# A change to a kernel

A Trainium2 kernel in raw Bass. Each change is traced through the code before it is run; then its result is given, and at the end why.

## The inputs

From the reference program:

~~~python
D_MODEL = 2048
BATCH = 1
SEQ = 256
DEPTH = 1
N_META = 16
CHUNK = 64
HG_CHUNK = 16
LEAD_PAD = CHUNK - N_META
EPS = 1e-6
NEG = -1e30
LB_FLOOR = 1e-30
HG_HEADS = 4
HG_KDIM = 128
HG_VDIM = 128
HG_KEY = HG_HEADS * HG_KDIM
HG_WIDTH = HG_HEADS * HG_VDIM
ML_HEADS = 4
ML_QK = 64
ML_V = 128
ML_QK_W = ML_HEADS * ML_QK
ML_WIDTH = ML_HEADS * ML_V
GATE_CAP = 15.0
SSM_HEADS = 16
SSM_HEADDIM = 64
SSM_WIDTH = SSM_HEADS * SSM_HEADDIM
SSM_STATE = 128
SSM_GROUPS = 4
SSM_BC = SSM_GROUPS * SSM_STATE
CONV_W = 4
CONV_CH = SSM_WIDTH + 2 * SSM_BC
D_MIX = HG_WIDTH + ML_WIDTH + SSM_WIDTH
IN_SPLITS = (HG_KEY, HG_KEY, HG_WIDTH, HG_WIDTH,
             ML_QK_W, ML_QK_W, ML_WIDTH, ML_WIDTH, ML_HEADS, ML_HEADS,
             SSM_WIDTH, CONV_CH, SSM_HEADS)
D_IN = sum(IN_SPLITS)
N_GROUPS_MOE = 4
EXPERTS_PER_GROUP = 8
N_EXPERTS = N_GROUPS_MOE * EXPERTS_PER_GROUP
TOP_K = 2
D_EXPERT = 512
MOE_BLOCK = 128
kernel_name = 'hymba_hgrn2_mlstm_ssd_hmoe'
~~~

The reference program's inputs, by name, type and shape:

~~~text
x: float32 [1, 256, 2048]
meta_tokens: float32 [16, 2048]
hg_lb_logits: float32 [1, 512]
norm_mix_w: float32 [1, 2048]
w_in: float32 [1, 2048, 6680]
hg_norm_w: float32 [1, 512]
ml_b_i: float32 [1, 4]
ml_b_f: float32 [1, 4]
ml_norm_w: float32 [1, 512]
ssm_conv_w: float32 [1, 4, 2048]
ssm_conv_b: float32 [1, 2048]
ssm_dt_bias: float32 [1, 16]
ssm_a_log: float32 [1, 16]
ssm_d: float32 [1, 16]
ssm_norm_w: float32 [1, 1024]
w_out: float32 [1, 2048, 2048]
norm_ffn_w: float32 [1, 2048]
moe_w_group: float32 [1, 2048, 4]
moe_b_group: float32 [1, 4]
moe_w_router: float32 [1, 4, 2048, 8]
moe_b_router: float32 [1, 4, 8]
moe_w1: float32 [1, 32, 2048, 512]
moe_w3: float32 [1, 32, 2048, 512]
moe_w2: float32 [1, 32, 512, 2048]
final_norm_w: float32 [2048]
~~~

## The kernel

This version passes the check below. Parts that the changes do not touch are left out, as marked.

~~~python
import numpy as np
import concourse.bass as bass
from concourse import mybir
from contextlib import ExitStack
class Steps:
    def __init__(self, eng, sem):
        self.eng, self.sem, self.n, self.reg, self.per = eng, sem, 0, None, 0
    def link(self, ins):
        ins.then_inc(self.sem, 1)
        self.n += 1
        self.eng.wait_ge(self.sem, self.n if self.reg is None else self.reg * self.per + self.n)
    def enter(self, reg, per):
        self.reg, self.per, self.before = reg, per, self.n
# ... lines 14 to 17 left out
def hymba_moe_layer(nc, x, meta_tokens, hg_lb_logits, norm_mix_w, w_in, hg_norm_w, ml_b_i, ml_b_f,
# ... lines 19 to 27 left out
    P = 128
    D = x.shape[2]
    NM = meta_tokens.shape[0]
    SEQ = x.shape[1]
    T = NM + SEQ
    KD = D // P
# ... lines 34 to 39 left out
    CONVW = ssm_conv_w.shape[1]
# ... lines 41 to 47 left out
    NB = SEQ // CAP
    NOV = (2 * SEQ) // (CAP + 1)
    NFB = (NB - 1) * NE
    C_IF = 3584
    C_Z = C_IF + 2 * MLH
    C_DT = C_Z + 3072
    CH = 256
    IG0 = 32
    NFD = MLH + SSH
    Z0, X0, B0, C0 = 0, 8, 16, 20
    HQ, HF, HV, HG_, MQ, MK, MV, MO = 24, 28, 32, 36, 40, 42, 44, 48
    NP_ = 52
    MIXED = [HG_ + i for i in range(4)] + [MO + i for i in range(4)] + [Z0 + i for i in range(8)]
    ORDER = [(HF, 4), (HQ, 4), (HV, 4), (X0, 8), (B0, 4), (C0, 4), (MQ, 2), (MK, 2), (MV, 4), (HG_, 4), (Z0, 8), (MO, 4)]
# ... lines 62 to 68 stand in the diff
    SLOT = 4096
    NSLOT = 6
    WS0, WS1, WD = 272, 144, TL
    PW_ = WS0 + WS1 + WD
    ctx = ExitStack()
    with ctx:
        def sb(name, shape, dt=f32):
            return ctx.enter_context(nc.sbuf_tensor(name, shape, dt))
        def sem(name):
            return ctx.enter_context(nc.semaphore(name))
        RING = NSLOT * SLOT
        big = sb("big", [P, RING + 2 * KD * T + NP_ * T])
        ring = big[:, 0:RING]
        uT = big[:, RING:RING + KD * T].rearrange("p (k t) -> p k t", t=T)
        hT = big[:, RING + KD * T:RING + 2 * KD * T].rearrange("p (k t) -> p k t", t=T)
        pflat = big[:, RING + 2 * KD * T:RING + (2 * KD + NP_) * T]
        proj = pflat.rearrange("p (a t) -> p a t", t=T)
# ... lines 86 to 90 left out
        MC = P // NM
        xmeta = ring[:, 5 * SLOT:5 * SLOT + D // MC]
        vT = proj[:, 8:8 + KD, :]
# ... lines 94 to 120 left out
        W = [Wb[:, i * 4 * T:(i + 1) * 4 * T].rearrange("p (h t) -> p h t", h=4) for i in range(2)]
        sq8 = Wb.rearrange("p (h t) -> p h t", h=8)
        conv = [proj[:, Z0 + i, :] for i in range(4)]
        sqH = EPb[:, 0:4 * T].rearrange("p (h t) -> p h t", h=4)
        ident = sb("ident", [P, P])
        ones = sb("ones", [P, T])
        before = sb("before", [P, P])
        mcaus = sb("mcaus", [P, PW_])
        LV = [1, 2, 4, 8, 16, 32, 64]
# ... lines 130 to 135 left out
        par = sb("par", [P, P + 4])
# ... lines 137 to 147 left out
        dgm = EPb[:, NA * P:NA * P + NM]
        sel16 = EPb[:, NA * P + NM:NA * P + 2 * NM]
# ... lines 150 to 158 left out
        pb = [ctx.enter_context(nc.psum_tensor(f"bank{i}", [P, 512], f32)) for i in range(8)]
# ... lines 160 to 207 left out
        LH = LV + [P, 2 * P]
        NLEV = len(LH)
        LWID = [T if h <= 8 or h == 2 * P else 2 * P for h in LH]
        PAR_DMAS = 10
        HEADS_AT = [[e for e in range(SSH) if 3 + e * 12 // SSH == u] for u in range(16)]
        LEVELS_AT = [[-1, 0], [1, 2], [3, 4], [5, 6], [7, 8]]
        s = {n: sem(n) for n in (
            "iotas counted t3_ps gmax pairs ranks gmax_e ov_ready gatew_in f_done out_sem "
            "par_in routerw_in in_a in_b in_ev pool_steps "
            "ones_ready ident_ready consts act_steps conv_done params_zeroed rms_ready gate_cols_in lb_diff lb_exp "
            "alog_exp gf_ready gcols_ready li_ready fd_x fd_tanh fd_e em_t em_exp in_tile conv_acc "
            "xv_T xv_ev e_ready e_exp sq_ready sum_ready rs_ready ssm_gated hsig hg_gate hlin hln z_gate "
            "hv_T hv_ev lv_d lv_e ml_e ml_exp ml_o ml_abs ml_h "
# ... lines 221 to 227 stand in the diff
        X_IN = [sem(f"tokens_in{a}") for a in range(NA)]
        meta_in = sem("meta_in")
        ssm_rows_in = [sem(f"ssm_rows_in{j}") for j in range(3)]
        m_in = [sem(f"expert_in{j}") for j in range(4)]
        half_in = sem("half_in")
        further_in = sem("further_in")
        PASS = {"pe": ("xs_ps", "xT_ps", "h1_ps", "h3_ps", "hT_ps", "y_ps", "cb_ps"),
                "act": ("xs_ev", "h1_ev", "silu_ev", "ys_ev"),
                "dve": ("oh_ready", "wo_ready", "xT_ev", "h3_ev", "hT_ready", "wt_ev", "y_acc")}
        further = {k: sem(f"further_steps_{k}") for k in PASS}
        PER = {k: len(v) + (7 if k != "act" else 0) for k, v in PASS.items()}
        def maker(name):
            return next(k for k, v in PASS.items() if name in v)
# ... lines 241 to 265 left out
        def routing(dve, V, step):
            def bc(ap, shape):
                return ap.to_broadcast(shape)
            dve.wait_ge(s["iotas"], 1)
            dve.wait_ge(s["ss_sq"], 5 * NA)
            V.tensor_reduce(ssum[:, :].unsqueeze(2), ss2[:, :, :], AX.X, ALU.add).then_inc(s["ss_sum"], 1)
# ... lines 272 to 274 left out
            for a in range(NA):
                last = V.scalar_tensor_tensor(L[:, a, :], pb[(4, 7)[a]][:, 0:LG], rs2[:, a:a + 1],
                                              brow[:, :], ALU.mult, ALU.add)
# ... lines 278 to 290 left out
            step.link(V.tensor_reduce(e8, esel.rearrange("p a g e -> p a e g"), AX.X, ALU.add))
# ... lines 292 to 299 left out
            step.link(V.scalar_tensor_tensor(ief, bc(igf, [P, NA, 2]), float(EPG), ief, ALU.mult, ALU.add))
# ... lines 301 to 304 left out
            V.tensor_tensor(chosen, OH[:, :, 0, :], OH[:, :, 1, :], ALU.add).then_inc(s["pairs"], 1)
            dve.wait_ge(s["ranks"], NA)
            step.link(V.scalar_tensor_tensor(RK[:, :, :], pb[7][:, 0:NA * NE].rearrange("p (a e) -> p a e", a=NA), 1.0,
                                             chosen, ALU.add, ALU.mult))
        def weights(dve, V, step):
# ... lines 310 to 312 left out
            step.link(V.tensor_reduce(gsum, rt_ex[:, :, 0:GRP], AX.X, ALU.add))
            step.link(V.scalar_tensor_tensor(wden, rt_ex[:, :, GRP:GRP + 1], 1.0, gsum, ALU.add, ALU.mult))
# ... lines 315 to 319 left out
            for a in range(NA):
                last = V.scalar_tensor_tensor(WE[:, a, :], OH[:, a, 1, :], w01[:, a, 1:2], WE[:, a, :],
                                              ALU.mult, ALU.add)
            step.link(last)
        AHEAD = 4
        def further_passes(V, step, i0):
            if i0 == 0:
# ... lines 327 to 329 left out
                step.link(V.tensor_tensor_scan(O_, ones[:, 0:NFB], F_, 0.0, ALU.mult, ALU.add))
# ... lines 331 to 354 left out
        def _(sp):
# ... lines 356 to 366 left out
            for c in range(2, (NIN + NOUT) // 2):
# ... lines 368 to 373 left out
                sp.wait_ge(s["in_tile"], 2 * c - 2)
# ... lines 375 to 381 left out
            sp.wait_ge(s["in_tile"], NIN + NOUT - 2)
            sp.dma_start(eslot(2)[:, 0:SLOT], rows_of(0, 0)).then_inc(m_in[2], 16)
            sp.wait_ge(s["in_tile"], NIN + NOUT)
# ... lines 385 to 419 left out
        def _(pool):
            V = nc.gpsimd
            step = Steps(pool, s["pool_steps"])
            V.memset(ones[:, :], 1.0).then_inc(s["ones_ready"], 1)
# ... lines 424 to 429 left out
            step.link(V.tensor_tensor(selq[:, :], ident[:, 0:CAP], ident[:, CAP:2 * CAP], ALU.add))
            for q in range(2, QR):
                step.link(V.tensor_tensor(selq[:, :], selq[:, :], ident[:, q * CAP:(q + 1) * CAP], ALU.add))
            V.tensor_copy(gsel[:, 0:NFD], selq[:, 0:NFD])
            V.tensor_copy(gsel[:, IG0:IG0 + MLH], selq[:, NFD:NFD + MLH])
            V.tensor_tensor(sel16, selq[:, 0:NM], selq[:, NM:2 * NM], ALU.add).then_inc(s["selq_ready"], 1)
            pool.wait_ge(s["v_ev"], 10)
            V.memset(mcaus[:, :], 1.0)
            V.memset(mlev[:, :, :], 0.0)
            for t0, n in ((HQ, 4), (MQ, 2), (HG_, 4), (Z0, 8), (MO, 4)):
                V.memset(proj[:, t0:t0 + n, 0:NM], 0.0)
            step.link(V.memset(before[:, :], 1.0))
            V.affine_select(out=before[:, :], in_=before[:, :], compare_op=ALU.is_gt, fill=0.0, base=0,
                            pattern=[[1, P]], channel_multiplier=-1)
            for c, n in ((0, P), (WS0, P), (WS0 + WS1, TL)):
                V.affine_select(out=mcaus[:, c:c + n], in_=mcaus[:, c:c + n], compare_op=ALU.is_ge, fill=0.0,
                                base=0, pattern=[[1, n]], channel_multiplier=-1)
            for li, h in enumerate(LV):
                m = mlev[:, li, :].rearrange("p (b r h) -> p b r h", r=2, h=h)[:, :, 1, :]
                step.link(V.memset(m, 1.0))
                step.link(V.affine_select(out=m, in_=m, compare_op=ALU.is_ge, fill=0.0, base=0,
                                          pattern=[[-2 * h, P // (2 * h)], [0, h]], channel_multiplier=1))
                last = V.affine_select(out=m, in_=m, compare_op=ALU.is_ge, fill=0.0, base=h - 1,
                                       pattern=[[2 * h, P // (2 * h)], [0, h]], channel_multiplier=-1)
# ... lines 454 to 459 stand in the diff
            V.iota(io_c[:, :], pattern=[[0, NB - 1], [1, NE]], base=0, channel_multiplier=0,
                   allow_small_or_imprecise_dtypes=True)
            V.iota(io_b[:, :], pattern=[[CAP, NB - 1], [0, NE]], base=CAP, channel_multiplier=0,
                   allow_small_or_imprecise_dtypes=True).then_inc(s["iotas"], 1)
            pool.wait_ge(s["g_rows"], 1)
            pool.dma_start(rows_d[0:SSH, :], gX[MLH:NFD, :]).then_inc(s["rows_out"], 16)
            pool.dma_start(rows_d[SSH:SSH + MLH, :], gG[:, :]).then_inc(s["rows_out"], 16)
            pool.dma_start(rows_d[SSH + MLH:SSH + 2 * MLH, :], gZ[0:MLH, :]).then_inc(s["rows_out"], 16)
            pool.wait_ge(s["rows_out"], 48)
            def spread_rows(dst, r0, n):
                return pool.dma_start(dst.rearrange("p r t -> p (r t)"),
                                      rows_d[r0:r0 + n, :].rearrange("r t -> (r t)").partition_broadcast(P))
            for p in range(SSH // 2):
                if p >= 3:
                    pool.wait_ge(s["e_ready"], p - 2)
                spread_rows(ssm_rows[p % 3], 2 * p, 2).then_inc(ssm_rows_in[p % 3], 16)
                if p == 2:
# ... lines 477 to 482 stand in the diff
            step = Steps(act, s["act_steps"])
            act.sem_inc(s["in_ev"], 6)
            act.dma_start(par_rows[PM:PM + 16, :], norm_mix_w[0].rearrange("(r c) -> r c", c=P)).then_inc(s["mix_in"], 16)
            for c in range(MC):
                act.dma_start(xmeta[NM * c:NM * (c + 1), :],
                              meta_tokens[:, c * (D // MC):(c + 1) * (D // MC)]).then_inc(meta_in, 16)
            par_dmas = [(par_rows[PF:PF + 16, :], norm_ffn_w[0].rearrange("(r c) -> r c", c=P)),
                        (par_rows[PH_:PH_ + 4, :], hg_norm_w[0].rearrange("(r c) -> r c", c=P)),
                        (par_rows[PL:PL + 4, :], ml_norm_w[0].rearrange("(r c) -> r c", c=P)),
                        (par_rows[PS:PS + 8, :], ssm_norm_w[0].rearrange("(r c) -> r c", c=P)),
                        (par_rows[PW:PW + 64, :], ssm_conv_w[0].rearrange("j (r c) -> (j r) c", c=P)),
                        (par_rows[PB:PB + 16, :], ssm_conv_b[0].rearrange("(r c) -> r c", c=P)),
                        (lb_rows[0:4, :], hg_lb_logits[0].rearrange("(r c) -> r c", c=P)),
# ... lines 496 to 499 left out
            V.activation(spare[:, 0:1], epsc[:, :], ACT.Ln)
            def row_squares(a):
# ... lines 502 to 504 left out
                V.activation(junk, src, ACT.Square, accum_out=ss3[:, a:a + 1]).then_inc(s["sums_in"], 1)
            def token_rows(i):
                a, g = i // 4, i % 4
                act.wait_ge(s["v_ev"], i + 1)
                V.activation(hT[:, 4 * g:4 * g + 4, NM + a * P:NM + (a + 1) * P],
                             pb[i % 4][:, :].rearrange("p (k t) -> p k t", k=4), ACT.Copy).then_inc(s["x_ev"], 1)
            for i in range(8):
                token_rows(i)
            act.wait_ge(s["v_ev"], 10)
            for h in range(2):
                last = V.activation(hT[:, :, :].rearrange("p (c h) t -> p h c t", h=2)[:, h, :, 0:NM],
                                    pb[4][:, h * P:(h + 1) * P].rearrange("p (c t) -> p c t", c=MC), ACT.Copy)
            last.then_inc(s["x_ev"], 1)
            for a in range(NA + 1):
                row_squares(a)
            act.wait_ge(s["R_ready"], 1)
            step.link(V.activation(Rb[:, :], pb[6][:, 0:T], ACT.Ln, scale=1.0 / D, bias=epsc[:, 0:1]))
            V.activation(Rb[:, :], Rb[:, :], ACT.Exp, scale=-0.5).then_inc(s["rms_ready"], 1)
            for dst, src in par_dmas:
                act.dma_start(dst, src).then_inc(s["par_in"], 16)
            assert len(par_dmas) == PAR_DMAS
            for dst, src in ((gcols[0:MLH, 0:1], ml_b_f), (gcols[MLH:NFD, 0:1], ssm_dt_bias),
                             (gcols[MLH:NFD, 1:2], ssm_a_log), (gcols[0:MLH, 2:3], ml_b_i)):
                act.dma_start(dst, src[0].rearrange("(r c) -> r c", c=1)).then_inc(s["gate_cols_in"], 16)
            act.wait_ge(s["gate_part"], 1)
            V.activation(gpart, pb[5][:, 0:T], ACT.Copy).then_inc(s["gate_sb"], 1)
            act.wait_ge(s["lb_diff"], 1)
            V.activation(lb4[:, 1, :], lb4[:, 0, :], ACT.Exp).then_inc(s["lb_exp"], 1)
            act.wait_ge(s["gate_cols_in"], 64)
            V.activation(gcols[:, 1:2], gcols[:, 1:2], ACT.Exp).then_inc(s["alog_exp"], 1)
            def tile_out(u, func=ACT.Copy):
                act.wait_ge(s["in_tile"], u + 1)
                V.activation(proj[:, TILES[u], FROM[TILES[u]]:T], pb[u % 4][:, FROM[TILES[u]]:T], func).then_inc(s["in_ev"], 1)
# ... lines 538 to 540 left out
            V.activation(gL[:, :], pb[6][IG0:IG0 + MLH, 0:T], ACT.Tanh, scale=1.0 / 15, bias=gcols[0:MLH, 2:3]).then_inc(
                s["li_ready"], 1)
            act.wait_ge(s["fd_x"], 1)
            V.activation(gX[0:MLH, :], gX[0:MLH, :], ACT.Tanh, scale=1.0 / 15).then_inc(s["fd_tanh"], 1)
            act.wait_ge(s["fd_x"], 2)
            step.link(V.activation(gQ[:, :], gX[:, :], ACT.Abs))
            V.activation(gQ[:, :], gQ[:, :], ACT.Exp, scale=-1.0).then_inc(s["fd_e"], 1)
            act.wait_ge(s["em_t"], 1)
            V.activation(gZ[0:MLH, :], gZ[0:MLH, :], ACT.Exp, scale=-1.0).then_inc(s["em_exp"], 1)
            def conv_out(t):
                act.wait_ge(s["conv_acc"], t + 1)
                V.activation(proj[:, X0 + t, :], conv[t % 4], ACT.Silu).then_inc(s["conv_done"], 1)
            def level_exp(l):
                act.wait_ge(s["lv_d"], l + 1)
                n = LWID[l]
                V.activation(W[l % 2][:, :, 0:n], W[l % 2][:, :, 0:n], ACT.Exp).then_inc(s["lv_e"], 1)
# ... lines 557 to 567 left out
            def pair_exp(p):
                act.wait_ge(s["e_ready"], p + 1)
                V.activation(E2[:, :, 0:WS0 + WS1], E2[:, :, 0:WS0 + WS1], ACT.Exp)
                V.activation(E2[0:TL, :, WS0 + WS1:PW_], E2[0:TL, :, WS0 + WS1:PW_],
                             ACT.Exp).then_inc(s["e_exp"], 1)
            def gate_exp(h):
                act.wait_ge(s["ml_e"], h + 1)
                V.activation(E2[:, h % 2, 0:WS0 + WS1], E2[:, h % 2, 0:WS0 + WS1], ACT.Exp, scale=-1.0)
                V.activation(E2[0:TL, h % 2, WS0 + WS1:PW_], E2[0:TL, h % 2, WS0 + WS1:PW_], ACT.Exp,
                             scale=-1.0).then_inc(s["ml_exp"], 1)
            def den_abs(h):
                act.wait_ge(s["ml_o"], h + 1)
                V.activation(mden[:, :], pb[7][:, 0:T], ACT.Abs).then_inc(s["ml_abs"], 1)
            def squares(made, count, src, sq):
                act.wait_ge(made, count)
                V.activation(sq, src, ACT.Square).then_inc(s["sq_ready"], 1)
# ... lines 584 to 593 stand in the diff
            V.activation(W[0][:, :, :], proj[:, HF:HF + 4, :], ACT.Sigmoid).then_inc(s["hsig"], 1)
            V.activation(proj[:, HF:HF + 4, :], proj[:, HF:HF + 4, :], ACT.Sigmoid, scale=-1.0).then_inc(s["hsig"], 1)
            tile_out(4)
            tile_out(5)
            act.wait_ge(s["hlin"], 1)
            V.activation(W[0][:, :, :], W[0][:, :, :], ACT.Ln).then_inc(s["hln"], 1)
            tile_out(6)
            tile_out(7)
            for u in range(8, 12):
                tile_out(u)
            level_exp(0)
            for u in range(12, 28):
                tile_out(u)
                if u < 15:
# ... lines 608 to 612 left out
                if u == 24:
                    squares(s["ho_ev"], HGH, proj[:, HQ:HQ + 4, :], sqH)
# ... lines 615 to 633 left out
            V.activation(proj[:, HG_:HG_ + 4, :], proj[:, HG_:HG_ + 4, :], ACT.Silu).then_inc(s["hg_gate"], 1)
            gate_exp(0)
            gate_exp(1)
            for u in range(40, 48):
# ... lines 638 to 641 left out
                if u == 43:
                    act.wait_ge(s["in_ev"], 4 + 44)
                    V.activation(proj[:, Z0:Z0 + 4, :], proj[:, Z0:Z0 + 4, :], ACT.Silu).then_inc(s["z_gate"], 1)
                    gate_exp(3)
                    den_abs(1)
                if u == 45:
                    den_abs(2)
                if u == 47:
                    act.wait_ge(s["in_ev"], 4 + 48)
                    V.activation(proj[:, Z0 + 4:Z0 + 8, :], proj[:, Z0 + 4:Z0 + 8, :], ACT.Silu).then_inc(s["z_gate"], 1)
                    den_abs(3)
            tile_out(48, ACT.Sigmoid)
            squares(s["ml_h"], MLH, mlo, sqH)
# ... lines 655 to 661 stand in the diff
            tile_out(51, ACT.Sigmoid)
            def token_squares(a, rows, sums_to, junk):
                V.activation(junk, rows, ACT.Square, accum_out=sums_to).then_inc(s["ss_sq"], 1)
            def token_copies(a, rows, k0, n):
                V.activation(u2[:, a, :].rearrange("t (c p) -> t c p", p=P)[:, :, 8 * k0:8 * (k0 + n)],
                             rows.rearrange("t (q c) -> t c q", c=KD), ACT.Copy).then_inc(s["u2_ev"], 1)
                V.activation(h2[:, a, k0 * P:(k0 + n) * P], rows, ACT.Copy).then_inc(s["t_ev"], 1)
            def group_squares(g):
                n = 4 if g < 3 else 3
                for a in range(NA):
                    act.wait_ge(s["t_ps"] if g < 3 else s["t3_ps"], (NA * g if g < 3 else 0) + a + 1)
                    token_squares(a, pb[5 + a][:, 0:n * P], ss2[:, a, g:g + 1], (xs, hs1)[a][:, 0:n * P])
            def group_copies(g):
# ... lines 675 to 690 left out
            V.activation(rs2[:, :], ssum[:, :], ACT.Sqrt, scale=1.0 / D, bias=epsc[:, 0:1]).then_inc(s["rms2"], 1)
# ... lines 692 to 695 left out
            V.activation(rt_ex, rt_ex, ACT.Exp).then_inc(s["gmax_e"], 1)
# ... lines 697 to 742 left out
            def root(a):
                act.wait_ge(s["f_sum"], a + 1)
                V.activation(frs[:, a:a + 1], frs[:, a:a + 1], ACT.Sqrt, scale=1.0 / D, bias=epsc[:, 0:1]).then_inc(
                    s["f_rms"], 1)
            def scaled(a):
                act.wait_ge(s["f_rs"], a + 1)
                act.wait_ge(s["f_g"], 4 * a + 4)
                V.activation(fout[:, a, 1024:2048], fout[:, a, 1024:2048], ACT.Copy,
                             scale=frs[:, a:a + 1]).then_inc(s["f_act"], 1)
# ... lines 752 to 762 left out
        def _(dve):
            V = nc.vector
            step = Steps(dve, s["dve_steps"])
            V.memset(epsc[:, :], EPS)
            V.memset(gcols[:, :], 0.0).then_inc(s["params_zeroed"], 1)
            dve.wait_ge(s["mix_T"], 1)
            V.tensor_copy(par[:, PM:PM + KD], pb[5][:, 0:KD]).then_inc(s["mix_ev"], 1)
            dve.wait_ge(s["mix_ev"], 1)
            for i in range(8):
                a, g = i // 4, i % 4
                dve.wait_ge(s["x_T"], i + 1)
                V.tensor_tensor(vT[:, 4 * g:4 * g + 4, NM + a * P:NM + (a + 1) * P],
                                pb[i % 4][:, :].rearrange("p (k t) -> p k t", k=4),
                                par[:, PM + 4 * g:PM + 4 * g + 4].unsqueeze(2).to_broadcast([P, 4, P]),
                                ALU.mult).then_inc(s["v_ev"], 1)
            dve.wait_ge(s["x_T"], 9)
            for h in range(2):
                V.tensor_tensor(vT.rearrange("p (c h) t -> p h c t", h=2)[:, h, :, 0:NM],
                                pb[4][:, h * P:(h + 1) * P].rearrange("p (c t) -> p c t", c=MC),
                                par[:, PM:PM + KD].rearrange("p (c h) -> p h c", h=2)[:, h, :].unsqueeze(2).to_broadcast(
                                    [P, MC, NM]), ALU.mult).then_inc(s["v_ev"], 1)
            dve.wait_ge(s["selq_ready"], 1)
            dve.wait_ge(s["sums_in"], NA + 1)
            for a in range(NA):
                V.tensor_scalar(dg[:, a, :], ident[:, :], ss3[:, a:a + 1], None, ALU.mult)
            V.tensor_scalar(dgm, sel16, ss3[:, NA:NA + 1], None, ALU.mult).then_inc(s["diag_ready"], 1)
# ... lines 789 to 792 left out
            last.then_inc(s["uT_ready"], 1)
            for u in range(2):
                dve.wait_ge(s["in_tile"], u + 1)
                V.tensor_tensor(proj[:, TILES[u], :], pb[u][:, 0:T], Rb[:, :], ALU.mult).then_inc(s["first_ev"], 1)
            dve.wait_ge(s["par_T"], 1)
            V.tensor_copy(par[:, KD:P + 4], pb[7][:, KD:P + 4]).then_inc(s["par_ev"], 1)
            dve.wait_ge(s["par_ev"], 1)
            V.tensor_tensor(lb4[:, 0, :], par[:, P:P + 4], par[:, P:P + 4], ALU.subtract).then_inc(s["lb_diff"], 1)
# ... lines 801 to 806 left out
            V.tensor_scalar(lb4[:, 0, :], lb4[:, 3, :], -1.0, 1.0, ALU.mult, ALU.add)
# ... lines 808 to 815 left out
            V.tensor_scalar(gX[:, :], pb[6][0:NFD, 0:T], gcols[:, 0:1], None, ALU.add).then_inc(s["fd_x"], 1)
# ... lines 817 to 819 left out
            step.link(V.tensor_scalar(gA[:, :], gQ[:, :], 2.0, None, ALU.add))
# ... lines 821 to 824 left out
            for c in (13, 11, 9, 7, 5, 3):
                step.link(V.scalar_tensor_tensor(gQ[:, :], gQ[:, :], 1.0 / c, gZ[:, :], ALU.add, ALU.mult))
            step.link(V.scalar_tensor_tensor(gQ[:, :], gQ[:, :], 1.0, gA[:, :], ALU.add, ALU.mult))
            step.link(V.tensor_scalar(gX[:, :], gX[:, :], 0.0, None, ALU.max))
            step.link(V.scalar_tensor_tensor(gA[:, :], gQ[:, :], 2.0, gX[:, :], ALU.mult, ALU.add))
            step.link(V.tensor_scalar(gQ[:, :], gA[:, :], gcols[:, 1:2], None, ALU.mult))
            step.link(V.tensor_tensor_scan(gX[:, :], ones[0:NFD, :], gQ[:, :], 0.0, ALU.mult, ALU.add))
            dve.wait_ge(s["li_ready"], 1)
            step.link(V.scalar_tensor_tensor(gL[:, :], gL[:, :], 15.0, gX[0:MLH, :], ALU.mult, ALU.subtract))
            step.link(V.tensor_tensor_scan(gG[:, :], gL[:, :], gL[:, :], 0.0, ALU.max, ALU.max))
            V.tensor_tensor(gZ[0:MLH, :], gG[:, :], gX[0:MLH, :], ALU.add).then_inc(s["em_t"], 1)
            dve.wait_ge(s["em_exp"], 1)
            V.tensor_scalar(gZ[0:MLH, :], gZ[0:MLH, :], 1e37, None, ALU.min).then_inc(s["g_rows"], 1)
            dve.wait_ge(s["g_col"], 1)
            for a, (_, n) in enumerate(TT):
                last = V.tensor_copy(colc[0:n, a, :], pb[6][0:n, 64 * a:64 * a + 2 * NFD + MLH])
# ... lines 841 to 846 stand in the diff
                acc, raw = conv[t % 4], proj[:, X0 + t, :]
                step.link(V.tensor_scalar(acc, raw, par[:, PW + 48 + t:PW + 49 + t], par[:, PB + t:PB + t + 1],
                                          ALU.mult, ALU.add))
                for j in (2, 1, 0):
                    d = CONVW - 1 - j
                    last = V.scalar_tensor_tensor(acc[:, d:T], raw[:, 0:T - d], par[:, PW + 16 * j + t:PW + 16 * j + t + 1],
                                                  acc[:, d:T], ALU.mult, ALU.add)
                    if j:
                        step.link(last)
                last.then_inc(s["conv_acc"], 1)
            def halves(t, l):
                h = LH[l]
                if l == NLEV - 1:
# ... lines 860 to 865 left out
            def level_diff(l):
                if l >= 2:
                    dve.wait_ge(s["lv_ps"], l - 1)
                h = LH[l]
# ... lines 870 to 874 left out
            def level_scale(l):
                dve.wait_ge(s["lv_e"], l + 1)
                wl, wr_ = halves(W[l % 2], l)
                kl, _ = halves(proj[:, HF:HF + 4, :], l)
                _, qr = halves(proj[:, HQ:HQ + 4, :], l)
                V.tensor_tensor(wl, wl, kl, ALU.mult)
                V.tensor_tensor(wr_, wr_, qr, ALU.mult).then_inc(s["lv_w"], 1)
            def level_store(l):
# ... lines 883 to 888 left out
                if l < 7:
# ... lines 890 to 896 left out
                    if l < 0 or LH[l] <= 8:
# ... lines 898 to 907 left out
            def head_copy(h):
                dve.wait_ge(s["ho_ps"], h + 1)
                V.tensor_copy(proj[:, HQ + h, :], pb[4 + h % 2][:, 0:T]).then_inc(s["ho_ev"], 1)
# ... lines 911 to 931 left out
            def ssm_out(c):
                dve.wait_ge(s["y_ready"], c + 1)
                V.scalar_tensor_tensor(proj[:, X0 + c, :], proj[:, X0 + c, :], dcol[:, c:c + 1],
                                       pb[6 + c % 2][:, 0:T], ALU.mult, ALU.add).then_inc(s["y_ev"], 1)
# ... lines 936 to 953 left out
                step.link(last)
                V.tensor_tensor(P2[:, h % 2, 0:WS0 + WS1], P2[:, h % 2, 0:WS0 + WS1],
                                mcaus[:, 0:WS0 + WS1], ALU.mult)
                V.tensor_tensor(P2[0:TL, h % 2, WS0 + WS1:PW_], P2[0:TL, h % 2, WS0 + WS1:PW_],
                                mcaus[0:TL, WS0 + WS1:PW_], ALU.mult).then_inc(s["ml_pt"], 1)
            def gate_out(h):
                if h == 0:
                    dve.wait_ge(s["floor_rows_in"], 16)
                dve.wait_ge(s["ml_o"], h + 1)
                dve.wait_ge(s["ml_abs"], h + 1)
                step.link(V.tensor_tensor(mden[:, :], mden[:, :], floor_rows[:, h, :], ALU.max))
                step.link(V.reciprocal(mden[:, :], mden[:, :]))
                V.tensor_tensor(mlo[:, h, :], mden[:, :], pb[6][:, 0:T], ALU.mult).then_inc(s["ml_h"], 1)
# ... lines 967 to 974 stand in the diff
            for h in range(HGH):
                V.tensor_scalar(W[0][:, h, :], W[0][:, h, :], lb4[:, 0, h:h + 1], lb4[:, 1, h:h + 1],
                                ALU.mult, ALU.add)
                last = V.tensor_scalar(proj[:, HF + h, :], proj[:, HF + h, :], lb4[:, 0, h:h + 1],
                                       lb4[:, 2, h:h + 1], ALU.mult, ALU.add)
            last.then_inc(s["hlin"], 1)
            dve.wait_ge(s["in_ev"], 4 + AT[HQ] + 4)
            V.tensor_scalar(proj[:, HQ:HQ + 4, :], proj[:, HQ:HQ + 4, :], float(P) ** -0.5, None,
                            ALU.mult).then_inc(s["hlin_q"], 1)
            dve.wait_ge(s["hln"], 1)
            for h in range(HGH):
                last = V.tensor_tensor_scan(cumT[:, h, :], ones[:, :], W[0][:, h, :], 0.0, ALU.mult, ALU.add)
            step.link(last)
# ... lines 988 to 1001 left out
            group_norm(0, proj[:, HQ:HQ + 4, :], rs4, 4, 1, PH_)
# ... lines 1003 to 1021 left out
            for h in range(HGH):
                last = V.tensor_tensor(proj[:, HG_ + h, :], proj[:, HG_ + h, :], proj[:, HQ + h, :], ALU.mult)
# ... lines 1024 to 1033 left out
            for c in range(4):
                V.tensor_tensor(proj[:, Z0 + c, :], proj[:, Z0 + c, :], proj[:, X0 + c, :], ALU.mult)
# ... lines 1036 to 1039 left out
            for c in range(4, 8):
                last = V.tensor_tensor(proj[:, Z0 + c, :], proj[:, Z0 + c, :], proj[:, X0 + c, :], ALU.mult)
            last.then_inc(s["ssm_gated"], 1)
            step.link(group_norm(1, mlo, rs4, 4, 1, PL))
            group_norm(2, proj[:, Z0:Z0 + 8, :], rs4z, 4, 2, PS).then_inc(s["z_done"], 1)
            dve.wait_ge(s["in_ev"], 4 + NIN)
            for h in range(MLH):
                last = V.tensor_tensor(proj[:, MO + h, :], proj[:, MO + h, :], mlo[:, h, :], ALU.mult)
            last.then_inc(s["norm_done"], 1)
            dve.wait_ge(s["routerw_in"], 80)
            dve.wait_ge(s["iotas"], 1)
            V.tensor_tensor(wr[:, :, :], wr[:, :, :], par[:, PF:PF + KD].unsqueeze(2).to_broadcast([P, KD, LG]),
                            ALU.mult).then_inc(s["wr_ready"], 1)
            for u in range(NOUT):
                dve.wait_ge(s["in_tile"], NIN + u + 1)
                V.tensor_tensor(hT[:, u, NM:T], hT[:, u, NM:T], pb[u % 4][:, 0:SEQ], ALU.add).then_inc(s["in_ev"], 1)
# ... lines 1056 to 1080 left out
            def sums(n, first=False, x=False):
                if not first:
                    reached(dve, "y_acc", n, x, part=7, back=1)
                for j in range(8):
                    a, d = j // 4, j % 4
                    reached(dve, "cb_ps", n, x, part=j)
                    V.tensor_tensor(h2[:, a, d * 512:(d + 1) * 512], h2[:, a, d * 512:(d + 1) * 512],
                                    pb[SUM_BANKS[j]][:, :], ALU.add).then_inc(signal("y_acc", x), 1)
# ... lines 1089 to 1168 left out
            for i, (a, d) in enumerate(LATE):
                dve.wait_ge(s["cb_ps"], 8 * (NE - 2) + i + 1)
                V.tensor_tensor(h2[:, a, d * 512:(d + 1) * 512], h2[:, a, d * 512:(d + 1) * 512],
                                pb[4 + i % 2][:, :], ALU.add).then_inc(s["y_acc"], 1)
# ... lines 1173 to 1175 left out
            def mean(a):
                dve.wait_ge(s["f_sq"], 4 + 2 * a + 2)
                V.tensor_reduce(frs[:, a:a + 1], fss[:, a, :], AX.X, ALU.add).then_inc(s["f_sum"], 1)
# ... lines 1179 to 1204 left out
        def _(pe):
            V = nc.tensor
            def product(outs, pairs, start=True, stop=True):
                n = len(pairs)
                for j, (a, b) in enumerate(pairs):
                    last = V.matmul(outs, a, b, start=start and j == 0, stop=stop and j == n - 1)
                return last
            pe.wait_ge(s["ones_ready"], 1)
            for _ in range(5):
                V.matmul(pb[6][:, 0:T], ones[:, 0:P], ones[:, :], start=True, stop=True)
            pe.wait_ge(s["ident_ready"], 1)
            pe.wait_ge(s["mix_in"], 16)
            V.transpose(pb[5][:, 0:KD], par_rows[0:KD, :], ident[0:KD, 0:KD]).then_inc(s["mix_T"], 1)
            for i in range(8):
# ... lines 1219 to 1221 left out
                if i >= 4:
                    pe.wait_ge(s["x_ev"], i - 3)
# ... lines 1224 to 1226 left out
                last.then_inc(s["x_T"], 1)
# ... lines 1228 to 1230 left out
            last.then_inc(s["x_T"], 1)
            def token_norms():
                pe.wait_ge(s["diag_ready"], 1)
                V.matmul(pb[6][:, 0:NM], ones[:, 0:P], dgm, start=True, stop=True)
                for a in range(NA):
                    last = V.matmul(pb[6][:, NM + a * P:NM + (a + 1) * P], ones[:, 0:P], dg[:, a, :], start=True, stop=True)
                last.then_inc(s["R_ready"], 1)
            def parameters():
                pe.wait_ge(s["par_in"], PAR_DMAS * 16)
                V.transpose(pb[7][:, 0:P], par_rows[:, :], ident[:, :])
                V.transpose(pb[7][:, P:P + 4], lb_rows[0:4, :], ident[0:4, 0:4]).then_inc(s["par_T"], 1)
            def tile(u):
# ... lines 1243 to 1245 left out
                if u in (4, 5):
                    pe.wait_ge(s["first_ev"], u - 3)
                pe.wait_ge(s["in_ev"], u + 1)
                if u == 2:
                    pe.wait_ge(s["uT_ready"], 1)
                product(pb[u % 4][:, f:T], [(wchunk(c % 2)[:, k, u % 2 * P:(u % 2 + 1) * P], uT[:, k, f:T])
                                            for k in range(KD)]).then_inc(s["in_tile"], 1)
            def first_tiles():
                pairs = [[(wchunk(0)[:, k, u * P:(u + 1) * P], vT[:, k, :]) for k in range(KD)] for u in range(2)]
                for _ in range(3):
                    V.matmul(pb[6][:, 0:T], ones[:, 0:P], ones[:, :], start=True, stop=True)
                pe.wait_ge(half_in, 16)
                pe.wait_ge(s["v_ev"], 10)
                pe.wait_ge(s["x_ev"], 6)
                pe.wait_ge(s["in_ev"], 2)
                product(pb[0][:, 0:T], pairs[0][0:8], stop=False)
                product(pb[1][:, 0:T], pairs[1][0:5], stop=False)
                token_norms()
                product(pb[1][:, 0:T], pairs[1][5:8], start=False, stop=False)
                pe.wait_ge(s["in_a"], 16)
                for u in range(2):
                    product(pb[u][:, 0:T], pairs[u][8:KD], start=False).then_inc(s["in_tile"], 1)
            def mixed(u, ks):
                c = u // 2
                last = None
                for k in ks:
                    last = V.matmul(pb[u % 4][:, 0:SEQ], wchunk(c % 2)[:, k, u % 2 * P:(u % 2 + 1) * P],
                                    proj[:, MIXED[k], NM:T], start=k == 0, stop=k == 7)
                return last
            def by_token(dst_bank, tile0, tiles, a):
                t, n = TT[a]
                for j in range(tiles):
                    last = V.transpose(dst_bank[0:n, j * P:(j + 1) * P], proj[:, tile0 + j, t:t + n], ident[:, :])
# ... lines 1279 to 1284 left out
            def v_by_token(c):
                if c:
                    pe.wait_ge(s["hv_ev"], c)
                by_token(pb[(7, 7, 7, 4, 5, 4)[c]], (HV, MV)[c // 3], 4, c % 3).then_inc(s["hv_T"], 1)
            def level(l):
                if l < 0:
                    pe.wait_ge(s["hlin"], 1)
                    pe.wait_ge(s["hlin_q"], 1)
                else:
                    pe.wait_ge(s["lv_w"], l + 1)
                    pe.wait_ge(s["lv_ev"], l + 1)
                b = 4
                ks = proj[:, HF:HF + 4, :] if l < 0 else W[l % 2]
                qs = proj[:, HQ:HQ + 4, :] if l < 0 else W[l % 2]
# ... lines 1299 to 1306 stand in the diff
                    elif l == 7:
                        last = V.matmul(pb[b][:, h * P:(h + 1) * P], ks[:, h, 0:P], qs[:, h, P:2 * P],
                                        start=True, stop=True)
                    else:
                        for a in range(2):
                            last = V.matmul(pb[b][:, (4 * a + h) * TL:(4 * a + h + 1) * TL],
                                            ks[:, h, a * P:(a + 1) * P], qs[:, h, 2 * P:T],
                                            start=True, stop=True)
                last.then_inc(s["lvd_ps"] if l < 0 else s["lv_ps"], 1)
            def head_out(h):
                if h < 2:
                    pe.wait_ge(s["lv_ev"], NLEV + 1)
                    pe.wait_ge(s["hv_ev"], NT)
                else:
# ... lines 1321 to 1331 stand in the diff
                by_token(pb[4 + m % 4], X0 + 4 * (m % 2), 4, m // 2).then_inc(s["xv_T"], 1)
            def ssm_pair(p):
                pe.wait_ge(s["pt_ready"], p + 1)
                if p >= 2:
                    pe.wait_ge(s["y_ev"], p - 1)
                bank = pb[6 + p % 2]
                for j, (c, a, t, n) in enumerate(SC):
                    r = TT[a][1]
                    for e in (2 * p, 2 * p + 1):
                        q = 64 * (e % 2)
                        last = V.matmul(bank[q:q + 64, t:t + n], xv[0:r, a, e * 64:(e + 1) * 64],
                                        P2[0:r, e % 2, c:c + n], start=j == 0, stop=j == NT - 1)
                last.then_inc(s["y_ready"], 1)
            def gate_products(h):
# ... lines 1346 to 1350 left out
                for c, a, t, n in SC:
                    r = TT[a][1]
                    last = V.matmul(pb[4 + h % 2][0:r, c:c + n], proj[q:q + 64, MK + h // 2, TT[a][0]:TT[a][0] + r],
                                    proj[q:q + 64, MQ + h // 2, t:t + n], start=True, stop=True)
                last.then_inc(s["ml_ps"], 1)
            def gate_sums(h):
# ... lines 1357 to 1363 left out
                causal(pb[7], lambda a, r: ones[0:r, 0:P],
                       lambda r, c, n: P2[0:r, h % 2, c:c + n]).then_inc(s["ml_o"], 1)
            first_tiles()
            pe.wait_ge(s["uT_ready"], 1)
            pe.wait_ge(s["gatew_in"], 48)
            pe.wait_ge(s["selq_ready"], 1)
# ... lines 1370 to 1373 left out
            last.then_inc(s["gate_part"], 1)
            parameters()
            tile(2)
            pe.wait_ge(s["gate_sb"], 1)
# ... lines 1378 to 1382 left out
            pe.wait_ge(s["g_rows"], 1)
# ... lines 1384 to 1388 left out
            last.then_inc(s["g_col"], 1)
            pe.wait_ge(s["g_colev"], 1)
# ... lines 1391 to 1394 left out
            for u in range(12, 28):
                tile(u)
                if u < 15:
                    if u == 12:
                        pe.wait_ge(s["in_ev"], 4 + 12)
                    v_by_token(u - 12)
                if u < 22:
                    level(u - 13)
                if u == 22:
                    head_out(0)
                    head_out(1)
                if u == 23:
                    head_out(2)
# ... lines 1408 to 1414 stand in the diff
                    for m in range(3):
                        x_by_token(m)
                if u == 27:
                    for m in range(3, 6):
                        x_by_token(m)
            for u in range(28, 40):
                tile(u)
                if u == 28:
                    pe.wait_ge(s["xv_ev"], 2 * NT)
                    pe.wait_ge(s["conv_done"], 16)
                    for g in range(SSG):
                        for c, a, t, n in SC:
                            r = TT[a][1]
                            last = V.matmul(pb[4 + g][0:r, c:c + n], proj[:, B0 + g, TT[a][0]:TT[a][0] + r],
                                            proj[:, C0 + g, t:t + n], start=True, stop=True)
                        last.then_inc(s["cb_ready"], 1)
                if 30 <= u < 38:
                    ssm_pair(u - 30)
                if u == 38:
                    v_by_token(3)
                    v_by_token(4)
            v_by_token(5)
            for u in range(40, 52):
                tile(u)
                if u == 40:
                    gate_products(0)
                if u in (41, 43, 45):
                    gate_products((u - 39) // 2)
                if u in (41, 43, 45, 47):
# ... lines 1444 to 1453 stand in the diff
                    pe.wait_ge((s["in_a"], s["in_b"])[c % 2], 16 * (c // 2 + 1))
                pe.wait_ge(s["in_ev"], u + 1)
            def by_rows(k):
                pe.wait_ge(s["in_ev"], 4 + NIN + k + 1)
                if k % 4 == 0 and k:
                    pe.wait_ge(s["t_ev"], NA * (k // 4))
                for a in range(NA):
                    dst = pb[a][:, 0:P] if k == KD - 1 else pb[5 + a][:, (k % 4) * P:(k % 4 + 1) * P]
                    last = V.transpose(dst, hT[:, k, NM + a * P:NM + (a + 1) * P], ident[:, :])
                    if k % 4 == 3:
                        last.then_inc(s["t_ps"], 1)
                    if k == KD - 2:
                        last.then_inc(s["t3_ps"], 1)
                for a in range(NA):
                    last = V.matmul(pb[(4, 7)[a]][:, 0:LG], hT[:, k, NM + a * P:NM + (a + 1) * P], wr[:, k, :],
# ... lines 1469 to 1479 left out
            for u in (NIN, NIN + 1):
                mixed(u, range(4, 8)).then_inc(s["in_tile"], 1)
            pe.wait_ge(s["wr_ready"], 1)
            for u in range(NIN + 2, NIN + NOUT):
                out_tile(u)
                mixed(u, (0, 1, 2, 3, 8, 9, 10, 11, 12, 13, 14, 15, 4, 5, 6, 7)).then_inc(s["in_tile"], 1)
# ... lines 1486 to 1489 left out
            def busy(times):
                for _ in range(times):
                    V.matmul(pb[3][:, 0:T], ones[:, 0:P], ones[:, :], start=True, stop=True)
            busy(13)
            pe.wait_ge(s["pairs"], 1)
            for a in range(NA):
                product(pb[7][:, a * NE:(a + 1) * NE],
                        [(ones[:, 0:P], chosen[:, j, :]) for j in range(a)] + [(before[:, :], chosen[:, a, :])]
                        ).then_inc(s["ranks"], 1)
            product(pb[2][:, 0:NE], [(ones[:, 0:P], chosen[:, a, :]) for a in range(NA)]).then_inc(s["counted"], 1)
# ... lines 1500 to 1687 left out
~~~

## The check

Each version is built for the chip and then run in the instruction-level simulator with its race detector on. The run must end, and the outputs must be finite and agree with the reference within bounds. A version can fail by a data race, a semaphore race, a deadlock, NaN or inf, wrong values, a read of memory that it has not written, or a refusal by the build. The simulator fills memory that was never written with NaN and refuses most reads of bytes that still belong to an earlier tile. The race detector takes semaphore waits and drains, with what follows from them, as order. Queue order serves between TensorE's matmuls and transposes, except in the row-tile case below; on another engine it does not order a compute instruction's write after an earlier compute instruction's read, whatever the distance. It also counts as data races, when nothing orders them, two engines on one PSUM bank and 32-partition quadrant, reads included; two matmuls from different row tiles of one tiling mode into one bank and quadrant; and two Pool instructions in which different Q7 cores both read or both write the same 16 partitions, the cores being counted from each operand's start partition. A wait on an engine's compute instruction covers its earlier compute instructions. Most reads of SBUF or PSUM bytes last written under another tensor's name are refused, padding included.

## Change 1, to the kernel above

~~~diff
--- before.py
+++ after.py
@@ -62,7 +62,8 @@
     TILES = [t0 + i for t0, n in ORDER for i in range(n)]
     COLS = [C_Z + P * t if t < HQ else P * (t - HQ) for t in TILES]
     FROM = [NM if t in range(Z0, Z0 + 8) or t in range(HQ, HQ + 4) or t in range(HG_, HG_ + 4)
-            or t in range(MQ, MQ + 2) or t in range(MO, MO + 4) else 0 for t in range(NP_)]
+            or t in range(MQ, MQ + 2) or t in range(MO, MO + 4) else NM - CONVW if t in range(C0, C0 + 4) else 0
+            for t in range(NP_)]
     AT = {t0: sum(m for _, m in ORDER[:i]) for i, (t0, n) in enumerate(ORDER)}
     NIN, NOUT = NP_, KD
     PM, PF, PH_, PL, PS, PW, PB = 0, 16, 32, 36, 40, 48, 112
@@ -221,7 +222,7 @@
             "nw_in wr_ready t_ps t_ev u2_ev ss_sq fw_in oh_ready wo_ready xs_ps xs_ev xT_ps xT_ev "
             "h1_ps h3_ps h1_ev h3_ev hT_ps silu_ev hT_ready wt_ev y_ps ys_ev cb_ps y_acc "
             "f_sq f_g f_rs f_act f_sum f_rms ss_sum rms2 "
-            "mix_in mix_T mix_ev v_ev sums_in selq_ready gate_part gate_sb first_ev dve_steps x_T x_ev par_T par_ev diag_ready R_ready uT_ready g_rows g_col g_colev "
+            "mix_in mix_T mix_ev v_ev sums_in selq_ready pairs_added gate_part gate_sb first_ev dve_steps x_T x_ev par_T par_ev diag_ready R_ready uT_ready g_rows g_col g_colev "
             "cb_ready cb_ev rows_out gate_rows_in floor_rows_in y_ready pt_ready y_ev lv_ps lv_w lvd_ps lv_ev ho_ps ho_ev "
             "ml_ps ml_pt norm_done lg_ready hlin_q hg_gated z_done"
         ).split()}
@@ -454,6 +455,9 @@
             last.then_inc(s["consts"], 1)
             V.memset(wr[:, :, GRP:GW], 0.0)
             V.memset(brow[:, GRP:GW], -3e38)
+            pool.wait_ge(s["in_tile"], 2)
+            pool.wait_ge(s["uT_ready"], 1)
+            V.memset(proj[:, C0:C0 + 4, 0:NM - CONVW], 0.0)
             V.iota(io_e[:, :], pattern=[[1, NE]], base=0, channel_multiplier=0, allow_small_or_imprecise_dtypes=True)
             V.iota(io_r[:, :], pattern=[[1, NB * CAP]], base=1, channel_multiplier=0,
                    allow_small_or_imprecise_dtypes=True)
@@ -477,6 +481,8 @@
                     spread_rows(gate_rows, SSH, MLH).then_inc(s["gate_rows_in"], 16)
             pool.wait_ge(s["e_ready"], SSH // 2)
             spread_rows(floor_rows, SSH + MLH, MLH).then_inc(s["floor_rows_in"], 16)
+            pool.wait_ge(s["sq_ready"], 3)
+            V.tensor_tensor(sq8[:, 0:4, NM:T], sq8[:, 0:4, NM:T], sq8[:, 4:8, NM:T], ALU.add).then_inc(s["pairs_added"], 1)
         @block.scalar
         def _(act):
             V = nc.scalar
@@ -584,10 +590,10 @@
             def inverse_rms(no, tiles, rs):
                 for g in range(4):
                     act.wait_ge(s["sum_ready"], 4 * no + g + 1)
-                    last = V.activation(rs[:, g, :], pb[4 + g][:, 0:T], ACT.Ln, scale=1.0 / (P * tiles),
+                    last = V.activation(rs[:, g, NM:T], pb[4 + g][:, NM:T], ACT.Ln, scale=1.0 / (P * tiles),
                                         bias=epsc[:, 0:1])
                 step.link(last)
-                V.activation(rs[:, :, :], rs[:, :, :], ACT.Exp, scale=-0.5).then_inc(s["rs_ready"], 1)
+                V.activation(rs[:, :, NM:T], rs[:, :, NM:T], ACT.Exp, scale=-0.5).then_inc(s["rs_ready"], 1)
             tile_out(3)
             act.wait_ge(s["in_ev"], 4 + 4)
             act.wait_ge(s["first_ev"], 2)
@@ -655,7 +661,8 @@
             act.dma_start(fw, final_norm_w.partition_broadcast(P)).then_inc(s["fw_in"], 16)
             act.dma_start(nwc[:, :], norm_ffn_w[0].rearrange("(p c) -> p c", c=KD)).then_inc(s["nw_in"], 16)
             tile_out(49, ACT.Sigmoid)
-            squares(s["ssm_gated"], 1, proj[:, Z0:Z0 + 8, :], sq8)
+            squares(s["ssm_gated"], 1, proj[:, Z0:Z0 + 8, :].rearrange("p (g j) t -> p j g t", j=2),
+                    sq8.rearrange("p (j g) t -> p j g t", j=2))
             inverse_rms(1, 1, rs4)
             tile_out(50, ACT.Sigmoid)
             inverse_rms(2, 2, rs4z)
@@ -841,6 +848,8 @@
             last.then_inc(s["g_colev"], 1)
             dve.wait_ge(s["g_colev"], 1)
             def conv_sum(t):
+                if t == C0 - X0:
+                    dve.wait_ge(s["iotas"], 1)
                 dve.wait_ge(s["in_ev"], 4 + AT[X0] + t + 1)
                 if t >= 4:
                     dve.wait_ge(s["conv_done"], t - 3)
@@ -967,8 +976,8 @@
             def group_norm(no, v, rs, groups, tiles, pcol):
                 dve.wait_ge(s["rs_ready"], no + 1)
                 for c in range(groups * tiles):
-                    last = V.scalar_tensor_tensor(v[:, c, :], v[:, c, :], par[:, pcol + c:pcol + c + 1],
-                                                  rs[:, c // tiles, :], ALU.mult, ALU.mult)
+                    last = V.scalar_tensor_tensor(v[:, c, NM:T], v[:, c, NM:T], par[:, pcol + c:pcol + c + 1],
+                                                  rs[:, c // tiles, NM:T], ALU.mult, ALU.mult)
                 return last
             V.memset(PHs[:, :, :], 0.0)
             dve.wait_ge(s["hsig"], 2)
@@ -1299,8 +1308,10 @@
                 for h in range(HGH):
                     if l < 7:
                         for a in range(2):
-                            last = V.matmul(pb[b + a][:, h * P:(h + 1) * P], ks[:, h, a * P:(a + 1) * P],
-                                            qs[:, h, a * P:(a + 1) * P], start=True, stop=True)
+                            dst, q = pb[b + a][:, h * P:(h + 1) * P], qs[:, h, a * P:(a + 1) * P]
+                            if l >= 0 and LH[l] >= 8:
+                                dst, q = (v.rearrange("p (b r h) -> p b r h", r=2, h=LH[l])[:, :, 1, :] for v in (dst, q))
+                            last = V.matmul(dst, ks[:, h, a * P:(a + 1) * P], q, start=True, stop=True)
                         if l < 0 or LH[l] <= 8:
                             last = V.matmul(pb[b + 2][0:TL, h * TL:(h + 1) * TL], ks[:, h, 2 * P:T],
                                             qs[:, h, 2 * P:T], start=True, stop=True)
@@ -1321,11 +1332,10 @@
                     pe.wait_ge(s["ho_ev"], h - 1)
                 causal(pb[4 + h % 2], lambda a, r: hv[0:r, a, h * P:(h + 1) * P],
                        lambda r, c, n: PHs[0:r, h, c:c + n]).then_inc(s["ho_ps"], 1)
-            def norm_sums(no, sq, tiles):
-                pe.wait_ge(s["sq_ready"], no + 1)
+            def norm_sums(sq):
                 for g in range(4):
-                    product(pb[4 + g][:, 0:T],
-                            [(ones[:, 0:P], sq[:, g * tiles + j, :]) for j in range(tiles)]).then_inc(s["sum_ready"], 1)
+                    V.matmul(pb[4 + g][:, NM:T], ones[:, 0:P], sq[:, g, NM:T], start=True, stop=True).then_inc(
+                        s["sum_ready"], 1)
             def x_by_token(m):
                 if m >= 4:
                     pe.wait_ge(s["xv_ev"], m - 3)
@@ -1408,7 +1418,8 @@
                     head_out(3)
                 if u == 25:
                     pe.wait_ge(s["ho_ev"], HGH)
-                    norm_sums(0, sqH, 1)
+                    pe.wait_ge(s["sq_ready"], 1)
+                    norm_sums(sqH)
                 if u == 26:
                     pe.wait_ge(s["rs_ready"], 1)
                     pe.wait_ge(s["conv_done"], 8)
@@ -1444,10 +1455,12 @@
                     gate_sums((u - 41) // 2)
                 if u == 49:
                     pe.wait_ge(s["ml_h"], MLH)
-                    norm_sums(1, sqH, 1)
+                    pe.wait_ge(s["sq_ready"], 2)
+                    norm_sums(sqH)
                 if u == 50:
                     pe.wait_ge(s["rs_ready"], 2)
-                    norm_sums(2, sq8, 2)
+                    pe.wait_ge(s["pairs_added"], 1)
+                    norm_sums(sq8[:, 0:4, :])
             def out_tile(u):
                 c = u // 2
                 if u % 2 == 0:
~~~

### Trace

1. The diff, hunk by hunk.
 - `FROM`: the four tiles C0..C0+3 (20 to 23) now start at NM - CONVW = 16 - 4 = 12.
 - Semaphore list: `pairs_added` is new.
 - Pool: waits `in_tile` 2 and `uT_ready` 1, then a memset of proj tiles 20..23, columns 0:12, before the iotas.
 - Pool end: waits `sq_ready` 3, then an in-place add of sq8[0:4] and sq8[4:8], columns 16:272, signalling `pairs_added`.
 - `inverse_rms`: columns NM:T only.
 - The third `squares`: tiles are permuted between source and sq8.
 - `conv_sum`: waits `iotas` at t = C0 - X0 = 12.
 - `group_norm`: columns NM:T only.
 - `level`: for LH 8, 16, 32, 64 the matmul writes only the odd half-blocks of pb[4] and pb[5].
 - `norm_sums`: one matmul per bank 4..7, columns NM:T; its wait moves to the callers at u = 25, 49, 50.

2. C tiles, values. `conv_sum` reads raw[0:T-d] with d = 1..3. Token 16 needs raw 13..16, all at or above 12, so C from token 16 on is unchanged. For tokens 0..11 raw is zero, and tokens 12..15 mix zeros with real values. C only enters as the moving operand, `proj[:, C0 + g, t:t + n]`, so its column t reaches only output column t of y. Does any consumer of y want columns below 16? `mixed` reads `proj[:, MIXED[k], NM:T]`, and the Z tiles already begin at NM. B and x keep all their columns, so what the meta tokens contribute to later tokens is intact. The values closed here are finite: silu of a bias.

3. C tiles, who writes columns 0:12. `tile_out` writes `FROM[...]:T`, hence 12:272; the memset writes 0:12, which is disjoint. The tiles sit inside `vT = proj[:, 8:8 + KD, :]`, so earlier contents matter. Readers of vT are `first_tiles` on PE, ending with the second `in_tile`, and the uT computation on DVE, ending with `uT_ready`. Pool waits for both. The row squares on ACT, should they read vT (the lines are left out), end in `sums_in`, which DVE awaits before `diag_ready` and so before `uT_ready`. Writers of vT are covered by the same DVE chain.

4. Does DVE see the memset? `conv_sum(12)` waits `iotas` 1, set by a Pool iota after the memset, and a wait on an engine's compute instruction covers its earlier compute instructions. ACT's `conv_out` rewrites the whole tile after `conv_acc`, which follows DVE's wait. The partitions start at 0 on every Pool instruction involved, so no Q7 core meets another's partitions.

5. Could the new Pool waits form a cycle? `in_tile` 2 needs `half_in`, `v_ev` 10, `x_ev` 6, `in_a` and `R_ready`'s source `diag_ready`, which needs `selq_ready`. Pool issued `selq_ready` well before, and `consts` comes before the new waits as well. `uT_ready` hangs on the same chain through Rb. `iotas` is now later, yet its printed waiters (`conv_sum(12)`, `wr_ready`, `routing`) are none of them upstream of the first two tiles. The following Pool wait, `g_rows`, comes from DVE work printed ahead of `conv_sum`. No cycle is visible.

6. Level matmuls. LH = 1, 2, 4, 8, 16, 32, 64, 128, 256; the condition holds for l = 3..6. For l = 3: dst is [128, 8, 8] out of a 128-column strip, q is the same shape from W[1]; for l = 6: [128, 1, 64]. Shapes match, each output stays within one bank, and the stationary operand remains 128 columns. Output partitions still come from dim 0.

7. What sits in the even half-blocks? `level(-1)` and l = 0..2 write all 512 columns of pb[4] and pb[5], four heads by 128, so those bytes are written and finite before l = 3. The Trainium skill's PSUM page says that `first_mm` clears bits, not data, and that unwritten bytes keep their old data for VectorE to read. Are the stale values used? The mask `mlev[:, li]` is zeroed whole and set to one only inside `[:, :, 1, :]`, exactly the r = 1 columns now computed. `level_store` is only partly printed; if it multiplies by mlev, finite stale numbers become zero. The masks at each of these levels select nothing in r = 0. The 16-column tail still goes whole into pb[6] for LH <= 8.

8. Third squares. Source view is (g j) to j g, destination (j g), so sq8[4j + g] holds the square of Z tile 2g + j. The add gives sq8[g] = tile 2g squared plus tile 2g+1 squared. Old `norm_sums` with tiles = 2 summed sq[2g] and sq[2g+1] per bank 4 + g, and `group_norm` uses rs[c // 2]: the same groups. The scale 1/(P*tiles) stays with `inverse_rms(2, 2, rs4z)`.

9. Order around the add. `sq_ready` rises on ACT alone: 1 after HQ, 2 after mlo, 3 after Z. Pool's wait of 3 therefore means the sq8 write. PE at u = 50 waits `pairs_added` 1 and then reads sq8[0:4]. Any later writer of Wb that was held by PE's sums or `rs_ready` 3 is now behind Pool's access too. The operands are SBUF fp32 at partition 0, legal on GpSimd. Does Pool reach this line in time? It needs `e_ready` 8 from the SSM pairs at u = 30..37 and its row DMAs, none dependent on u = 50. ACT does not wait for Pool's add before `squares`, directly or through DVE or PE, so no loop closes.

10. Norm counts. Each `norm_sums` call gives four increments of `sum_ready`, total 12; `inverse_rms(no)` waits 4*no + g + 1, up to 12. The old wait no + 1 became 1, 2 at u = 25, 49, and `pairs_added` at 50. PE writes pb[4+g][:, 16:272] and ACT reads the same columns. Exp reads rs[:, :, 16:272], all written by Ln and joined by `step.link`.

11. Columns 0:16 left alone by `group_norm`: HG times HQ, MO times mlo and Z times X still run over full rows, on data written earlier (Pool zeros, `head_copy`, `gate_out`). They stay finite unnormalised values, and `mixed` and the residual take NM:T. rs columns 0:16 lose their printed reader.

12. Weighing. The riskiest new access is the Pool memset inside vT, closed by `pool.wait_ge(s["in_tile"], 2)` with `uT_ready` and by `conv_sum`'s wait on `iotas`. Next is the partial level write, which depends on masked reads in partly unprinted `level_store`; the mask layout fits precisely. No printed line leads to a failure, so a pass is forecast.

Verdict before the run: it passes the check (chance of passing: 84 in 100).

### Result

The version passed the check. It also gave the right result on a Trainium2 chip.

## Why change 1 passed

A near version failed with a data race:

~~~text
RaceCondition: Single-core race (core 0)
WRITE(big) without proper synchronization with prior op READ(big) which is DVE instruction #20, but this WRITE is only synchronized with DVE instructions through #16.
Prior Instruction I-993 : DVE TensorTensor out=[dt.float32@big_set+27840:[[47424, 128], [1, 1088]]] in=[dt.float32@big_set+38720:[[47424, 128], [1, 1088]], dt.float32@Rb_set:[[272, 128], [0, 4], [1, 272]]] op=AluOpType.mult  update:S[uT_ready]++1
Current Instruction I-410 :  PL Memset wait:S[in_tile]>=2 out=[dt.float32@big_set+38720:[[47424, 128], [272, 4], [1, 12]]] mode=Const constant=0 
~~~

From that version to this one:

~~~diff
--- before.py
+++ after.py
@@ -457,4 +457,5 @@
             V.memset(brow[:, GRP:GW], -3e38)
             pool.wait_ge(s["in_tile"], 2)
+            pool.wait_ge(s["uT_ready"], 1)
             V.memset(proj[:, C0:C0 + 4, 0:NM - CONVW], 0.0)
             V.iota(io_e[:, :], pattern=[[1, NE]], base=0, channel_multiplier=0, allow_small_or_imprecise_dtypes=True)
~~~

The easiest place to break is the new Pool memset of `proj[:, C0:C0 + 4, 0:NM - CONVW]`. Tiles 20 to 23 lie inside `vT = proj[:, 8:8 + KD, :]`, as vT tiles 12 to 15. DVE reads vT to make uT, and PE reads it in `first_tiles`.

The near version kept only `pool.wait_ge(s["in_tile"], 2)`. That covers PE's reads, and DVE's work only as far as PE itself had waited; before its second `in_tile` PE waits for `diag_ready`, and only after it for `uT_ready`. The message names the pair: I-993, a DVE multiply by `Rb` reading offset 38720, and I-410, the Pool memset at 38720. The offset recounts as 33280 + 20 * 272, tile C0. It puts the unsynchronised read at DVE #20 and the covered part at #16, and I-993 carries `uT_ready`.

The added `pool.wait_ge(s["uT_ready"], 1)` orders that last DVE read before the memset. On the other side, `conv_sum` waits for `iotas`, set by a later Pool instruction, before it reads the zeros. The deciding rule comes from the check as stated and the message: a write after another engine's read needs a semaphore path. The SBUF page gives no such ordering; the overview calls unsynchronised concurrent access a real hazard.

The trace in hindsight. The forecast was right. Step 3 decided it: it saw that the C tiles lie in vT and that the last reads of both separate readers must be covered, which the near version's race confirms.

Step 2 has one false detail: "tokens 12..15 mix zeros with real values". With d up to 3, token 15 reads raw 12 to 15, all real; only tokens 12 to 14 mix. The conclusion stands.

Step 7 rested on the partly omitted `level_store`, with its "if it multiplies by mlev"; step 3 rested on the omitted uT lines and row squares. The pass settles both doubts for this check, and the chip run gave the right result. Step 9's remark on later writers of Wb was not traced to a printed line; the pass leaves no reported race there.

To carry over. When a memset is moved into a region that aliases an earlier buffer, list every engine that reads the old buffer and check that the writer waits for each one's last read, since a wait on one reader's signal covers another engine only as far as that reader had itself waited.
